# A change to a kernel

A Trainium2 kernel in Tile. Each change is traced through the code before it is run; then its result is given, and at the end why.

## The reference

~~~python
import jax, jax.numpy as jnp
from jax import lax
import numpy as np
D_MODEL = 2048
BATCH = 1
SEQ = 256
DEPTH = 1
CHUNK = 64
HEAD_DIM = 128
MIX_WIDTH = D_MODEL
N_HEADS_FOX = MIX_WIDTH // (2 * HEAD_DIM)
N_HEADS_SB = MIX_WIDTH // (2 * HEAD_DIM)
WIDTH_FOX = N_HEADS_FOX * HEAD_DIM
WIDTH_SB = N_HEADS_SB * HEAD_DIM
IN_COLS = 3 * WIDTH_FOX + N_HEADS_FOX + 3 * WIDTH_SB
D_FF = ((8 * D_MODEL // 3 + 255) // 256) * 256
CONV_WIDTH = 3
Q_BLOCK = 128
EPS = 1e-6
kernel_name = "fox_stickbreak_hybrid_convffn"
def rms_norm(x, g):
    x32 = x.astype(jnp.float32)
    y = x32 * lax.rsqrt(jnp.mean(x32 * x32, axis=-1, keepdims=True) + EPS)
    return (y * g.astype(jnp.float32)).astype(x.dtype)
def to_heads(t, n_heads):
    b, s, _ = t.shape
    return t.reshape(b, s, n_heads, HEAD_DIM).transpose(0, 2, 1, 3)
def from_heads(t):
    b, h, s, d = t.shape
    return t.transpose(0, 2, 1, 3).reshape(b, s, h * d)
def to_blocks(t):
    b, h, s = t.shape[:3]
    nb = s // Q_BLOCK
    t = t.reshape((b, h, nb, Q_BLOCK) + t.shape[3:])
    return jnp.moveaxis(t, 2, 0)
def from_blocks(t):
    nb, b, h, qb, d = t.shape
    return jnp.moveaxis(t, 0, 2).reshape(b, h, nb * qb, d)
def forgetting_attention(q, k, v, c):
    s_len = k.shape[2]
    scale = HEAD_DIM ** -0.5
    k_pos = jnp.arange(s_len)
    k32 = k.astype(jnp.float32)
    c32 = c.astype(jnp.float32)
    def block(args):
        qi, ci, bi = args
        logits = jnp.einsum('bhqd,bhkd->bhqk', qi.astype(jnp.float32), k32) * scale
        logits = logits + ci[..., None] - c32[:, :, None, :]
        q_pos = bi * Q_BLOCK + jnp.arange(Q_BLOCK)
        mask = k_pos[None, :] <= q_pos[:, None]
        logits = jnp.where(mask, logits, -jnp.inf)
        p = jax.nn.softmax(logits, axis=-1)
        return jnp.einsum('bhqk,bhkd->bhqd', p.astype(v.dtype), v)
    nb = s_len // Q_BLOCK
    out = lax.map(block, (to_blocks(q), to_blocks(c32), jnp.arange(nb)))
    return from_blocks(out)
def stick_breaking_attention(q, k, v):
    s_len = k.shape[2]
    scale = HEAD_DIM ** -0.5
    k_pos = jnp.arange(s_len)
    k32 = k.astype(jnp.float32)
    def block(args):
        qi, bi = args
        z = jnp.einsum('bhqd,bhkd->bhqk', qi.astype(jnp.float32), k32) * scale
        q_pos = bi * Q_BLOCK + jnp.arange(Q_BLOCK)
        mask = k_pos[None, :] < q_pos[:, None]
        log_beta = jax.nn.log_sigmoid(z)
        log_one_minus = jnp.where(mask, log_beta - z, 0.0)
        key_axis = log_one_minus.ndim - 1
        suffix = lax.cumsum(log_one_minus, axis=key_axis, reverse=True) - log_one_minus
        weights = jnp.where(mask, jnp.exp(log_beta + suffix), 0.0)
        return jnp.einsum('bhqk,bhkd->bhqd', weights.astype(v.dtype), v)
    nb = s_len // Q_BLOCK
    out = lax.map(block, (to_blocks(q), jnp.arange(nb)))
    return from_blocks(out)
def hybrid_mixer(h, w_in_l, b_forget_l, q_norm_l, k_norm_l, out_norm_fox_l, out_norm_sb_l, w_out_l):
    proj = h @ w_in_l
    splits = [WIDTH_FOX, 2 * WIDTH_FOX, 3 * WIDTH_FOX, 3 * WIDTH_FOX + N_HEADS_FOX,
              3 * WIDTH_FOX + N_HEADS_FOX + WIDTH_SB, 3 * WIDTH_FOX + N_HEADS_FOX + 2 * WIDTH_SB]
    qa, ka, va, fa, qb, kb, vb = jnp.split(proj, splits, axis=-1)
    qa = rms_norm(to_heads(qa, N_HEADS_FOX), q_norm_l)
    ka = rms_norm(to_heads(ka, N_HEADS_FOX), k_norm_l)
    log_f = jax.nn.log_sigmoid((fa + b_forget_l).astype(jnp.float32))
    c = jnp.cumsum(log_f, axis=1).transpose(0, 2, 1)
    out_a = forgetting_attention(qa, ka, to_heads(va, N_HEADS_FOX), c)
    out_b = stick_breaking_attention(to_heads(qb, N_HEADS_SB), to_heads(kb, N_HEADS_SB),
                                     to_heads(vb, N_HEADS_SB))
    merged = jnp.concatenate([rms_norm(from_heads(out_a), out_norm_fox_l),
                              rms_norm(from_heads(out_b), out_norm_sb_l)], axis=-1)
    return merged @ w_out_l
def conv_ffn(h, w_up_l, conv_w_l, conv_b_l, w_down_l):
    u = h @ w_up_l
    c = u.shape[-1]
    u = lax.conv_general_dilated(
        u, conv_w_l[:, None, :].astype(u.dtype), window_strides=(1,),
        padding=[(CONV_WIDTH - 1, 0)], dimension_numbers=('NWC', 'WIO', 'NWC'),
        feature_group_count=c) + conv_b_l
    gate, val = jnp.split(u, 2, axis=-1)
    return (jax.nn.silu(gate) * val) @ w_down_l
def setup_inputs(seed: int = 0) -> dict:
    key = jax.random.key(seed)
    ks = jax.random.split(key, 14)
    nrm = jax.random.normal
    f32 = jnp.float32
    return {
        "x": nrm(ks[0], (BATCH, SEQ, D_MODEL), f32),
        "attn_norm": 1.0 + 0.02 * nrm(ks[1], (DEPTH, D_MODEL), f32),
        "w_in": nrm(ks[2], (DEPTH, D_MODEL, IN_COLS), f32) * D_MODEL ** -0.5,
        "b_forget": 3.0 + 0.5 * nrm(ks[3], (DEPTH, N_HEADS_FOX), f32),
        "q_norm": 1.0 + 0.02 * nrm(ks[4], (DEPTH, HEAD_DIM), f32),
        "k_norm": 1.0 + 0.02 * nrm(ks[5], (DEPTH, HEAD_DIM), f32),
        "out_norm_fox": 1.0 + 0.02 * nrm(ks[6], (DEPTH, WIDTH_FOX), f32),
        "out_norm_sb": 1.0 + 0.02 * nrm(ks[7], (DEPTH, WIDTH_SB), f32),
        "w_out": nrm(ks[8], (DEPTH, MIX_WIDTH, D_MODEL), f32) * MIX_WIDTH ** -0.5,
        "ffn_norm": 1.0 + 0.02 * nrm(ks[9], (DEPTH, D_MODEL), f32),
        "w_up": nrm(ks[10], (DEPTH, D_MODEL, 2 * D_FF), f32) * D_MODEL ** -0.5,
        "conv_w": nrm(ks[11], (DEPTH, CONV_WIDTH, 2 * D_FF), f32) * CONV_WIDTH ** -0.5,
        "conv_b": 0.02 * nrm(ks[12], (DEPTH, 2 * D_FF), f32),
        "w_down": nrm(ks[13], (DEPTH, D_FF, D_MODEL), f32) * D_FF ** -0.5,
    }
def reference(x, attn_norm, w_in, b_forget, q_norm, k_norm, out_norm_fox, out_norm_sb,
              w_out, ffn_norm, w_up, conv_w, conv_b, w_down):
    for layer in range(DEPTH):
        h = rms_norm(x, attn_norm[layer])
        x = x + hybrid_mixer(h, w_in[layer], b_forget[layer], q_norm[layer], k_norm[layer],
                             out_norm_fox[layer], out_norm_sb[layer], w_out[layer])
        h = rms_norm(x, ffn_norm[layer])
        x = x + conv_ffn(h, w_up[layer], conv_w[layer], conv_b[layer], w_down[layer])
    return x
_drawn_inputs = setup_inputs
def setup_inputs(seed=0):
    import zlib
    import numpy as np
    out = dict(_drawn_inputs(seed))
    spreads = {}
    factors = {'q_norm': 6.291,
     'k_norm': 5.396,
     'out_norm_fox': 5.074,
     'out_norm_sb': 5.313,
     'ffn_norm': 4.844,
     'conv_b': 5.169}
    for name, (base, spread) in spreads.items():
        noise = np.random.default_rng([zlib.crc32(name.encode()), seed]).standard_normal(out[name].shape)
        drawn = base * np.exp(spread * noise) if base else spread * noise
        out[name] = __import__('jax').numpy.asarray(drawn.astype(out[name].dtype))
    for name, factor in factors.items():
        out[name] = (out[name] * factor).astype(out[name].dtype)
    return out
~~~

## The kernel

This version passes the check below. Parts that the changes do not touch are left out, as marked.

~~~python
# ... lines 1 to 5 stand in the diff
from concourse._compat import with_exitstack
F32 = mybir.dt.float32
F32R = mybir.dt.float32r
AF = mybir.ActivationFunctionType
ALU = mybir.AluOpType
AX = mybir.AxisListType
P = 128
D = 2048
S = 256
NT = S // P
KT = D // P
HD = 128
NH = 8
WF = NH * HD
IN_COLS = 6 * WF + NH
DFF = 5632
# ... lines 22 to 29 left out
AHEAD = 200
# ... lines 31 to 54 left out
):
# ... lines 56 to 59 left out
    wi, wo, wu, wd = w_in[0], w_out[0], w_up[0], w_down[0]
    const = ctx.enter_context(tc.tile_pool(name="const", bufs=1))
    big = ctx.enter_context(tc.tile_pool(name="big", bufs=1))
    small = ctx.enter_context(tc.tile_pool(name="small", bufs=4))
    psa = ctx.enter_context(tc.tile_pool(name="psa", bufs=2, space=bass.MemoryType.PSUM))
    psb = ctx.enter_context(tc.tile_pool(name="psb", bufs=2, space=bass.MemoryType.PSUM))
    def f32(t):
        return t.bitcast(F32)
    NC2 = 2 * NFT
    cs = const.tile([P, C_MF], F32, name="cs")
    prow = const.tile([50, P], F32, name="prow")
    bf = const.tile([P, NH], F32, name="bf")
    x2 = big.tile([P, NT, D], F32, name="x2", tag="x2")
    xt = [x2[:, t, :] for t in range(NT)]
# ... lines 74 to 78 left out
    def load_parameters(masks):
        r0 = KT
        for src, n in (
            (ffn_norm, KT), (out_norm_fox, NH), (out_norm_sb, NH), (q_norm, 1), (k_norm, 1)
        ):
            nc.sync.dma_start(prow[r0 : r0 + n, :], src[0].rearrange("(n p) -> n p", p=P))
# ... lines 85 to 87 left out
        nc.sync.dma_start(bf, b_forget.to_broadcast([P, NH]))
    def rsqrt(out_, ss, scale, n):
# ... lines 90 to 92 left out
        dve.tensor_scalar(a, ss, scale, EPS, op0=ALU.mult, op1=ALU.add)
        act.activation(y, a, AF.Ln)
        act.activation(y, y, AF.Exp, scale=-0.5)
        dve.tensor_tensor(u, a, y, op=ALU.mult)
        dve.tensor_tensor(u, u, y, op=ALU.mult)
        dve.tensor_scalar(u, u, -0.5, 1.5, op0=ALU.mult, op1=ALU.add)
        dve.tensor_tensor(out_, y, u, op=ALU.mult)
    pcol = const.tile([P, 50], F32, name="pcol")
    ga = const.tile([P, KT], F32, name="ga")
    g_ffn = pcol[:, KT : 2 * KT]
    g_fox, g_sb = pcol[:, 2 * KT : 2 * KT + NH], pcol[:, 2 * KT + NH : 2 * KT + 2 * NH]
    g_q, g_k = pcol[:, 48:49], pcol[:, 49:50]
    def columns(dst, rows, n):
# ... lines 106 to 112 stand in the diff
            for t in range(NT):
                nc.tensor.transpose(
                    ps[:, j, t * P : (t + 1) * P], xt[t][:, (k + j) * P : (k + j + 1) * P], ident
# ... lines 116 to 126 stand in the diff
        for t in tiles:
            junk = late.tile([P, 512], F32, name="junk", tag="raw", bufs=4)
            act.activation(junk, xt[t][:, c * 512 : (c + 1) * 512], AF.Square, accum_out=ss[:, t, c : c + 1])
    def token_factors(ss, n, diagonal=True):
        rstd = const.tile([P, NT], F32, name=f"rstd{n}")
        ssum = small.tile([P, NT], F32, name="ssum", tag="ssum")
        dve.tensor_reduce(ssum, ss, axis=AX.X, op=ALU.add)
        rsqrt(rstd, ssum, 1.0 / D, NT)
        dg = []
        for t in range(NT if diagonal else 0):
            dg.append(small.tile([P, P], F32, name="dg", tag="dg", bufs=2))
            dve.tensor_scalar(dg[t], ident, rstd[:, t : t + 1], None, op0=ALU.mult)
# ... lines 139 to 146 left out
    waiting, heads = deque(), deque()
    def step():
        for g in list(waiting)[:WINDOW]:
            if next(g, g) is g:
                waiting.remove(g)
        stepped = 0
        while stepped < min(WINDOW, len(heads)):
            g = heads[stepped]
            if next(g, g) is g:
                heads.remove(g)
            else:
                stepped += 1
    def finish():
        while waiting or heads:
            step()
    def load(src):
        raw = wraw.tile([P, 2048], F32, name="w_raw", tag="w_raw")
        a, b = src.shape[1:]
        nc.sync.dma_start(raw[:, : a * b].rearrange("p (a b) -> p a b", a=a), src)
        return raw
    def split(raw, a, b):
        hi = whi.tile([P, 2048], F32R, name="w_hi", tag="w_hi")
        lo = wlo.tile([P, 2048], F32R, name="w_lo", tag="w_lo")
        n = a * b
        act.copy(hi[:, :n], raw[:, :n])
        dve.tensor_tensor(lo[:, :n], raw[:, :n], f32(hi[:, :n]), op=ALU.subtract)
        return (
            hi[:, :n].rearrange("p (a b) -> p a b", a=a),
            lo[:, :n].rearrange("p (a b) -> p a b", a=a),
        )
    def weights(src, a, b):
        with tc.high_priority(offset=AHEAD):
            return split(load(src), a, b)
    def rows_of(w, k0, n, c0, cols):
        return w[k0 * P : (k0 + n) * P, c0 : c0 + cols].rearrange("(k p) c -> p k c", p=P)
    def in_three(accs, parts, n, lhs, starts, stops, more=False):
        hi, lo = parts
        order = [(i, l, hi) for i in range(n) for l in range(2)] + [(i, 0, lo) for i in range(n)]
        for j, (i, l, r) in enumerate(order):
            for t, o in enumerate(accs):
                nc.tensor.matmul(
                    o, lhs(i, l, t), r[:, i, :], start=starts and j == 0,
                    stop=stops and j == 3 * n - 1, skip_group_check=more,
# ... lines 190 to 196 stand in the diff
            in_three(
                [acc[:, t, :cols] for t in range(NT)], parts, 4,
# ... lines 199 to 215 stand in the diff
            for product in (low, high) if low_first else (high, low):
                for i in range(i0, i0 + n):
                    for j in range(2):
                        product(8 * kh + i, i, j)
    def feature_major(w, c0, pool, tag):
        acc = pool.tile([P, 2, 512], F32, name="pu", tag=tag)
        for kh in range(2):
            from_features(acc, weights(rows_of(w, 8 * kh, 8, c0, 2 * P), 8, 2 * P), kh, low_first=kh == 1)
            step()
        return acc
    def summed(pool, acc, tag, **kw):
        t2 = pool.tile([P, 2, S], F32, name="t2", tag=tag, **kw)
        with tc.high_priority(offset=2 * AHEAD):
            act.copy(t2, acc[:, :, S:])
            dve.tensor_tensor(t2, acc[:, :, :S], t2, op=ALU.add)
        return t2
    with ExitStack() as actx:
        at = actx.enter_context(tc.tile_pool(name="at", bufs=1))
        pss = actx.enter_context(tc.tile_pool(name="pss", bufs=2, space=bass.MemoryType.PSUM))
        tmp = actx.enter_context(tc.tile_pool(name="tmp", bufs=2))
        wraw = actx.enter_context(tc.tile_pool(name="wraw", bufs=3))
        whi = actx.enter_context(tc.tile_pool(name="whi", bufs=2))
# ... lines 238 to 244 stand in the diff
            ps = psb.tile([P, 4, P], F32, name="ps_h", tag="t")
            for h in range(4):
                nc.tensor.transpose(ps[:, h, :], rows[:, h * HD : (h + 1) * HD], ident)
            full, hi, lo = dst[t]
            for o in (full, hi):
                if o is not None:
                    act.activation(o, ps, AF.Identity, scale=scale)
            if lo is not None:
                dve.scalar_tensor_tensor(lo, ps, scale, f32(hi), op0=ALU.mult, op1=ALU.subtract)
        def fox_rows(acc, dst, g, steps=2):
            rows = []
            for t in range(NT):
                raw = late.tile([P, 512], F32, name="raw", tag="raw", bufs=4)
                scaled(raw, acc[:, t, :], t)
                rows.append(raw)
            for t in range(NT):
                raw = rows[t]
                r3 = raw.rearrange("p (h d) -> p h d", h=4)
                sq = late.tile([P, 512], F32, name="sq", tag="raw", bufs=4)
                dve.tensor_tensor(sq, raw, raw, op=ALU.mult)
                ss = small.tile([P, 4], F32, name="ss", tag="ss")
                dve.tensor_reduce(ss, sq.rearrange("p (h d) -> p h d", h=4), axis=AX.X, op=ALU.add)
                r = small.tile([P, 4], F32, name="r", tag="r")
                rsqrt(r, ss, 1.0 / HD, 4)
                dve.tensor_tensor(r3, r3, r.unsqueeze(2).to_broadcast([P, 4, HD]), op=ALU.mult)
            for _ in range(steps):
                yield
# ... lines 272 to 279 stand in the diff
            if len(done) == NH:
# ... lines 281 to 287 stand in the diff
            act.activation(o[:, 0, :], po, AF.Identity, scale=g[:, h : h + 1])
            dve.scalar_tensor_tensor(
                o[:, 1, :], po, g[:, h : h + 1], f32(o[:, 0, :]), op0=ALU.mult, op1=ALU.subtract
            )
            if h == 0:
                act.activation(ssq[group], po, AF.Square)
            else:
                sq = tmp.tile([P, S], F32, name="osq", tag="t1", bufs=3)
                act.activation(sq, po, AF.Square)
                dve.tensor_tensor(ssq[group], ssq[group], sq, op=ALU.add)
        zeros = at.tile([P, S], mybir.dt.bfloat16, name="zeros")
# ... lines 299 to 304 left out
        idle = pss.tile([P, S], F32, name="idle", tag="s")
        def keep_busy(n):
            for _ in range(n):
                nc.tensor.matmul(idle, zeros[:, :P], zeros, start=True, stop=True)
        ss1 = const.tile([P, NT, 4], F32, name="ss1")
        def opening():
            acc = psa.tile([P, NT, 512], F32, name="acc", tag="acc")
            pairs = [[(0, 1), (1, 1)]] + [[(0, 2)]] * 7
            raws, parts = [], []
            def load_w(c, which=None, queue=nc.sync):
                if c == len(raws):
                    raw = wraw.tile([P, 2048], F32, name="w_raw", tag="w_raw")
                    raws.extend([raw[:, :1024], raw[:, 1024:]])
                for i, n in [(which, 1)] if which is not None else [(0, 2)]:
                    queue.dma_start(
                        raws[c][:, i * 512 : (i + n) * 512].rearrange("p (a b) -> p a b", a=n),
                        rows_of(wi, 2 * c + i, n, 0, 512),
                    )
            def split_w(c):
                hi = whi.tile([P, 2048], F32R, name="w_hi", tag="w_hi")
                lo = wlo.tile([P, 2048], F32R, name="w_lo", tag="w_lo")
                parts.append([t[:, :1024].rearrange("p (a b) -> p a b", a=2) for t in (hi, lo)])
                for i, n in pairs[c]:
                    cols = slice(i * 512, (i + n) * 512)
                    if c == i == 0:
                        dve.tensor_copy(hi[:, cols], raws[c][:, cols])
                        for k in range(2):
                            transposed_split(k, ga, 1)
                    elif c == 1:
                        for j in range(2):
                            half = slice(512 * j, 512 * (j + 1))
                            dve.tensor_copy(hi[:, half], raws[c][:, half])
                        transposed_split(2, ga)
                    else:
                        act.copy(hi[:, cols], raws[c][:, cols])
                    dve.tensor_tensor(
                        lo[:, cols], raws[c][:, cols], f32(hi[:, cols]), op=ALU.subtract
                    )
            def multiply(c, i, n, high):
                hi, lo = (p[:, i : i + n] for p in parts[c])
                order = [(j, l, hi) for j in range(n) for l in range(2)] if high else [(j, 0, lo) for j in range(n)]
# ... lines 346 to 352 stand in the diff
            nc.scalar.dma_start(prow[:KT, :], attn_norm[0].rearrange("(n p) -> n p", p=P))
            act.preload_act_table_set("natural_log_exp_and_others")
            load_w(0, 0)
            load_w(0, 1, nc.scalar)
            load_x(2, 2)
            load_w(1, 0, nc.scalar)
            load_w(1, 1)
            load_x(4, 2)
            load_w(2)
            load_x(6, 2)
            load_w(3)
# ... lines 364 to 368 left out
            columns(ga, prow[:KT, :], KT)
            split_w(0)
            keep_busy(4)
            def behind(c):
# ... lines 373 to 377 left out
            behind(0)
# ... lines 379 to 381 left out
            for c in range(1, 8):
                if c < 7:
                    behind(c)
# ... lines 385 to 390 left out
            return acc
        with tc.high_priority(offset=AHEAD), tc.manual_schedule(
# ... lines 393 to 396 left out
        masks = at.tile([P, 2 * P], F32, name="masks")
        load_parameters(masks)
        rstd1, _ = token_factors(ss1, 1, diagonal=False)
# ... lines 400 to 403 left out
        go_on = at.tile([P, 3 * P], F32, name="go_on")
        nc.gpsimd.memset(go_on, 1.0)
        nc.gpsimd.memset(go_on[:, P - 1 : P], 0.0)
        gq = const.tile([P, 1], F32, name="gq")
        dve.tensor_scalar(gq, g_q, QSCALE, None, op0=ALU.mult)
        low = big.tile([P, 2, 16 * P], F32R, name="low", tag="x2")
# ... lines 410 to 412 left out
        def full_tile(name):
            return at.tile([P, 4, P], F32, name=name, tag="full", bufs=4)
        def high_tile(name):
            return at.tile([P, 4, S], F32R, name=name, tag="high", bufs=2)
        def fox_queries(half):
            hi, lo = (of_four(low[:, half, 4 * P * i : 4 * P * (i + 1)]) for i in range(2))
            return (full_tile(f"qA{half}"), None, None), (None, hi, lo)
        def fox_keys(half):
            hi, lo = high_tile(f"kA{half}"), of_four(low[:, half, 8 * P :])
            return (full_tile(f"kA{half}_0"), hi[:, :, :P], lo[:, :, :P]), (None, hi[:, :, P:], lo[:, :, P:]), (hi, lo)
        def of_parts(o, a, b, start, stop):
            for i, (j, k) in enumerate(((0, 0), (0, 1), (1, 0))):
                nc.tensor.matmul(o, a[j], b[k], start=start and i == 0, stop=stop and i == 2)
# ... lines 426 to 432 stand in the diff
            scaled(rest, acc[:, 1, :], 1)
            dve.scalar_tensor_tensor(
                lo, acc[:, 0, :], rstd1[:, 0:1], f32(hi), op0=ALU.mult, op1=ALU.subtract
            )
        lf = at.tile([P, NT, NH], F32, name="lf")
        for j in range(3):
            acc = project(2 * WF + 344 * j, 344)
            n = 344 if j < 2 else 336
            for t in range(NT):
                if j == 2:
                    dve.scalar_tensor_tensor(
                        lf[:, t, :], acc[:, t, 336:344], rstd1[:, t : t + 1], bf,
                        op0=ALU.mult, op1=ALU.add,
                    )
            values([v[:, 344 * j : 344 * j + n] for v in vA], acc[:, :, :n])
        c_of = at.tile([P, NT, NH], F32, name="c_of")
        minus_c = [at.tile([P, 4, S], F32, name=f"minus_c{i}", tag=f"minus_c{i}") for i in range(2)]
        dram = actx.enter_context(tc.tile_pool(name="dram", bufs=1, space=bass.MemoryType.DRAM))
        c_rows = dram.tile([NH, S], F32, name="c_rows")
        def gates():
            la = tmp.tile([P, NT, NH], F32, name="la", tag="la")
            act.activation(la, lf, AF.Abs)
            act.activation(la, la, AF.Exp, scale=-1.0)
            act.activation(la, la, AF.Ln, bias=1.0)
            dve.scalar_tensor_tensor(lf, lf, 0.0, la, op0=ALU.min, op1=ALU.subtract)
            yield
            pr = psb.tile([P, S], F32, name="pcr", tag="t")
            for t in range(NT):
                nc.tensor.transpose(pr[:NH, t * P : (t + 1) * P], lf[:, t, :], ident)
            sums = tmp.tile([P, S], F32, name="sums", tag="t1", bufs=3)
            dve.tensor_tensor_scan(
                sums[:NH], go_on[:NH, P:], pr[:NH], 0.0, op0=ALU.mult, op1=ALU.add
            )
            mine = tmp.tile([P, S], F32, name="mine", tag="t1", bufs=3)
            act.activation(mine[:NH], sums[:NH], AF.Identity, scale=-1.0)
            yield
            pc = psb.tile([P, NT, NH], F32, name="pc", tag="t")
            for t in range(NT):
                nc.tensor.transpose(pc[:, t, :], sums[:NH, t * P : (t + 1) * P], ident[:NH, :NH])
            dve.tensor_copy(c_of, pc)
            nc.gpsimd.dma_start(c_rows, mine[:NH])
# ... lines 474 to 476 left out
        waiting.append(gates())
        step()
# ... lines 479 to 490 left out
        def transposed_weights(e, name):
            pt = pss.tile([P, 3, P], F32, name="ps_p", tag="s")
# ... lines 493 to 496 left out
            act.copy(w[:, 0], pt0)
            act.copy(w1, pt[:, 2, :])
            dve.tensor_tensor(w[:, 1], pt0, f32(w[:, 0]), op=ALU.subtract)
            return w, w1
        def fox_head(h, qT, kT, first):
            while any(g in waiting for g in first):
                yield
            ps = pss.tile([P, 3, P], F32, name="ps_s", tag="s")
            s0, s1 = ps[:, 0, :], ps[:, 1:3, :].rearrange("p a b -> p (a b)")
# ... lines 506 to 508 left out
            scored.append(h)
# ... lines 510 to 532 left out
        for half in range(2):
            if half:
                qT = fox_queries(1)
                waiting.append(fox_rows(project(512, 512), qT, gq, 3))
# ... lines 537 to 540 left out
            waiting.append(fox_rows(project(WF + 512 * half, 512), kT, g_k))
            step()
            first = list(waiting)
            for h in range(4 * half, 4 * half + 4):
                heads.append(fox_head(h, qT, kT, first))
        B0 = 3 * WF + NH
        R1 = at.tile([P, S], F32, name="R1")
# ... lines 548 to 551 left out
        def sb_heads(c0, scale, parts):
            heads = []
            for i in range(0, 4, 2):
                acc = feature_major(wi, c0 + i * P, psa, "acc")
                t2 = summed(tmp, acc, "t2", bufs=1)
                dve.scalar_tensor_tensor(
                    t2, t2, scale, R1.unsqueeze(1).to_broadcast([P, 2, S]), op0=ALU.mult, op1=ALU.mult
                )
                full, hi, lo = parts(i)
                some = t2[:, :, S - hi.shape[2] :]
                act.copy(hi, some)
                act.copy(full, t2[:, :, :P])
                dve.tensor_tensor(lo, some, f32(hi), op=ALU.subtract)
                heads.extend((full[:, j, :], hi[:, j, :], lo[:, j, :]) for j in range(2))
            return heads
        def last_rows(name, n):
            return [late.tile([P, 4 * P], F32R, name=name, tag="raw", bufs=4) for _ in range(n)]
        def sb_queries(half):
            places = []
            def parts(i):
                if not places:
                    assert scored[:4] == [0, 1, 2, 3]
                    two = last_rows("q1_parts", 2) if half else [low[:, 0, 4 * P * j : 4 * P * (j + 1)] for j in (2, 3)]
                    places.extend((full_tile(f"qB{half}_0"), *(of_four(t) for t in two)))
                return tuple(o[:, i : i + 2, :] for o in places)
            return sb_heads(B0 + 512 * half, QSCALE, parts)
        def sb_keys(half):
            places = []
            def parts(i):
                if not places:
                    lows = last_rows("k1_low", 2) if half else [low[:, 0, 4 * P * j : 4 * P * (j + 1)] for j in range(2)]
                    places.extend((full_tile(f"kB{half}_0"), high_tile(f"kB{half}"), lows))
                full, hi, lows = places
                return full[:, i : i + 2, :], hi[:, i : i + 2, :], lows[i // 2].rearrange("p (h s) -> p h s", h=2)
            return sb_heads(B0 + WF + 512 * half, 1.0, parts)
        def backwards(t):
            n = t.shape[1]
            end = t[:, n - 1 :]
            return bass.AP(tensor=end.tensor, offset=end.offset, ap=[list(end.ap[0]), [-1, n]])
        def sb_head(h, qT, kT, v):
            (q0, *q), (k0, *k) = qT[h % 4], kT[h % 4]
            ps = pss.tile([P, 3, P], F32, name="ps_z", tag="s")
            zz = ps.rearrange("p a b -> p (a b)")
            nc.tensor.matmul(ps[:, 0, :], q0, k0, start=True, stop=False)
            of_parts(ps[:, 1:3, :].rearrange("p a b -> p (a b)"), q, k, False, True)
            scored.append(NH + h)
            e = tmp.tile([P, 3, P], F32, name="e", tag="pr")
            flat = e.rearrange("p a b -> p (a b)")
            act.activation(flat, zz, AF.Abs)
            act.activation(flat, flat, AF.Exp, scale=-1.0)
            act.activation(flat, flat, AF.Ln, bias=1.0)
# ... lines 603 to 606 left out
            dve.scalar_tensor_tensor(sp, zz, 0.0, flat, op0=ALU.max, op1=ALU.add)
            dve.tensor_tensor(diagonal, diagonal, limit2, op=ALU.min)
            dve.tensor_tensor_scan(
                backwards(after), backwards(go_on), backwards(sp), 0.0, op0=ALU.mult, op1=ALU.add
            )
            dve.tensor_tensor(flat, zz, after, op=ALU.subtract)
            act.activation(flat, flat, AF.Exp)
            diagonal = e[:, 0::2, :]
            dve.tensor_tensor(diagonal, diagonal, limit2, op=ALU.min)
            yield
            yield
            w, w1 = transposed_weights(e, "w")
            yield
# ... lines 620 to 628 stand in the diff
                heads.append(sb_head(h, qT, kT, v))
            acc = project(B0 + 2 * WF + 512 * half, 512)
            assert not half or not any(g in heads for g in earlier)
            v.extend(
                at.tile([P, 512], dt, name=f"{name}{half}", tag=tag, bufs=1)
                for name, dt, tag in (("vB", F32R, "vB"), ("vBlo", F32R, "minus_c0"), ("vBt1", F32, "vBt1"))
            )
# ... lines 636 to 650 stand in the diff
                    xt[:] = [x2[:, t, :] for t in range(NT)]
                    for t in range(NT):
                        nc.gpsimd.dma_start(xt[t], xf[t * P : (t + 1) * P, :])
                if c == 0:
                    pg = psb.tile([P, NT], F32, name="pg", tag="t")
                    for t in range(NT):
                        nc.tensor.matmul(
                            pg[:, t : t + 1], ssq[group][:, t * P : (t + 1) * P], ones[:, 0:1],
# ... lines 659 to 672 stand in the diff
    whi = ctx.enter_context(tc.tile_pool(name="whi2", bufs=3))
    wraw = ctx.enter_context(tc.tile_pool(name="wraw2", bufs=4))
    wsum = ctx.enter_context(tc.tile_pool(name="wsum", bufs=1))
    ff = ctx.enter_context(tc.tile_pool(name="ff", bufs=2))
    fu = ctx.enter_context(tc.tile_pool(name="fu", bufs=1))
    psf = ctx.enter_context(tc.tile_pool(name="psf", bufs=2, space=bass.MemoryType.PSUM))
    crow = ff.tile([NC2, 4, P], F32, name="crow", tag="val", bufs=1)
    nc.sync.dma_start(crow[:, :3, :], conv_w[0].rearrange("w (n p) -> n w p", p=P))
    nc.sync.dma_start(crow[:, 3, :], conv_b[0].rearrange("(n p) -> n p", p=P))
    up = [fu.tile([P, 2, 2 + S], F32, name=f"up{i}") for i in range(2)]
    for u in up:
# ... lines 684 to 691 left out
    def new_step(load, sums, prepare, matmuls, follow=None):
        steps.append((load, sums, prepare, matmuls, follow))
    class Part:
        def __init__(self, f_lo, f_hi):
            self.f_lo, self.f_hi = f_lo, f_hi
            self.pairs, self.gates, self.sums = [], [], []
    def convolved(ps, f0, tag, bufs):
        u = up[f0 // 2 % 2 ^ (f0 >= NFT)]
        yield
        t2 = ff.tile([P, 2, S], F32, name="t2", tag="t2")
        act.copy(t2, ps[:, :, S:])
        dve.tensor_tensor(t2, ps[:, :, :S], t2, op=ALU.add)
        R = tokens[0].unsqueeze(1).to_broadcast([P, 2, S])
        dve.tensor_tensor(u[:, :, 2:], t2, R, op=ALU.mult)
        yield
        yield
        a = ff.tile([P, 2, S], F32, name=tag, tag=tag, bufs=bufs)
        taps = [ff.tile([P, 2, S], F32, name="tap", tag="t2") for _ in range(2)]
        for j in range(2):
            f = f0 + j
            act.activation(
                a[:, j, :], u[:, j, 2:], AF.Identity,
                scale=ccol[:, 2, f : f + 1], bias=ccol[:, 3, f : f + 1],
            )
        for w in range(2):
            for j in range(2):
                f = f0 + j
                act.activation(
                    taps[w][:, j, :], u[:, j, w : w + S], AF.Copy, scale=ccol[:, w, f : f + 1]
                )
        yield
        for tap in taps:
            dve.tensor_tensor(a, a, tap, op=ALU.add)
        return a
    def gate_follows(part, ps, f0):
        a = yield from convolved(ps, f0, "gate", 4)
        yield
        act.activation(a, a, AF.Silu)
        part.gates.append(a)
    T5, S2, S4, T7 = (0, 1), (1, 1), (1, 0), (0, 0)
    def val_follows(part, ps, f0):
        a = yield from convolved(ps, NFT + f0, "val", 1)
        gate = part.gates[(f0 - part.f_lo) // 2]
        dve.tensor_tensor(gate, gate, a, op=ALU.mult)
        yield
        g2 = ff.tile([P, 2, 2, S], F32R, name="g2", tag="g2", bufs=7)
        act.copy(g2[:, 0], gate)
        yield
        dve.tensor_tensor(g2[:, 1], gate, f32(g2[:, 0]), op=ALU.subtract)
        part.pairs.append(g2)
        if part.f_hi == NFT:
            return
        half = (part.f_hi - part.f_lo) // 4
        n = len(part.pairs) - 1 - half
        if n >= 0:
            g1, g2 = part.gates[n], part.gates[n + half]
            a11, a21 = g1[:, :, :P], g1[:, :, P:]
            a12, a22 = g2[:, :, :P], g2[:, :, P:]
            dve.tensor_tensor(a11, a11, a21, op=ALU.subtract)
# ... lines 751 to 765 left out
    def up_pieces(part, f0, follows):
        c0 = f0 * P + (DFF if follows is val_follows else 0)
        cell = []
        def piece(kh):
# ... lines 770 to 774 left out
            def matmuls():
                if kh == 0:
                    cell.append(psa.tile([P, 2, 512], F32, name="pu", tag="acc"))
# ... lines 778 to 783 left out
    def added(c, ps, t, op=ALU.add, final=False, n=512):
        xs = xt[t][:, c : c + n]
        dve.tensor_tensor(xs, xs, ps, op=op)
# ... lines 787 to 789 left out
    def down_in_seven(part, c0, last_of_all):
        nk = (part.f_hi - part.f_lo) // 2
        w11, w12, w21, w22 = (
# ... lines 793 to 797 left out
        def of_sums(q):
            n, t = q
            return lambda i, p, _: part.sums[i // 2][:, p, n, i % 2, t * P : (t + 1) * P]
        def plus(into, src):
            nc.gpsimd.dma_start(
                mem[into][:, : nk * 512].rearrange("p (a b) -> p a b", a=nk), src, accum_op=ALU.add
            )
        def product(bank, new, lhs, weights, to, op=ALU.add, load_=None, sums=None, then=None):
            t, h = to
            def loads():
                for name, src in load_ or ():
                    mem[name] = load(src)
            def prepare():
                mem["parts", bank, to] = split(mem[weights], nk, 512)
                if then:
                    then()
            def matmuls():
                if new:
                    pool, tag = (psf, "a") if bank == "bank_a" else (psb, "t")
                    mem[bank] = pool.tile([P, 512], F32, name=bank, tag=tag)
                in_three([mem[bank]], mem["parts", bank, to], nk, lhs(), new, True, more=not new)
            new_step(
                loads, sums, prepare, matmuls,
                lambda: added(c0 + 512 * h, mem[bank], t, op),
            )
# ... lines 823 to 828 left out
        product(
            "bank_b", True, lambda: of_sums(T5), "w", (1, 1), load_=[("12", w12)],
            sums=first_sum, then=lambda: (plus("w", w22), plus("12", w22)),
# ... lines 832 to 846 left out
    def down_plain(part, c):
# ... lines 848 to 851 left out
        def piece(kh):
# ... lines 853 to 857 left out
            def product(some):
                hi, lo = mem["parts"]
                order = [(i, l, hi) for i in range(4) for l in range(2)] + [(i, 0, lo) for i in range(4)]
                for j, (i, l, r) in enumerate(order):
                    g = part.pairs[2 * kh + i // 2][:, :, i % 2]
                    for (t, c0, cols), o in some:
                        nc.tensor.matmul(
                            o, of_half(g, l, t), r[:, i, c0 : c0 + cols],
                            start=kh == 0 and j == 0, stop=kh == n - 1 and j == 11,
                        )
            def matmuls():
                if kh == 0 and ends:
                    for i, (_, _, cols) in enumerate(sizes):
                        pool, tag = ((psa, "acc"), (psf, "a"), (psb, "t"))[i]
                        cells.append(pool.tile([P, 512], F32, name="bank_a", tag=tag)[:, :cols])
                elif kh == 0:
                    acc = psa.tile([P, NT, 512], F32, name="acc", tag="acc")
# ... lines 875 to 886 left out
    for f_lo, f_hi in FFN_PARTS:
        part = Part(f_lo, f_hi)
# ... lines 889 to 911 left out
    for n in range(-LOAD, len(steps) + 8):
        def at(ahead, what):
            if 0 <= n + ahead < len(steps) and steps[n + ahead][what]:
                return steps[n + ahead][what]()
        with tc.high_priority(offset=2 * AHEAD) if n < 0 else nullcontext():
# ... lines 917 to 945 left out
def kernel(**inputs):
# ... lines 947 to 955 left out
    for name, a in given.items():
        arrays[f"in_{name}_dram"] = a
        args.append(nc.dram_tensor(f"in_{name}_dram", a.shape, _mybir.dt.from_np(a.dtype), kind="ExternalInput").ap())
    for i, (shape, dtype) in enumerate(_OUTS):
        dt = _mybir.dt.from_np(_np.dtype(dtype))
        args.append(nc.dram_tensor(f"out_{i}_dram", shape, dt, kind="ExternalOutput").ap())
# ... lines 962 to 966 left out
~~~

## The check

Each version is built for the chip and then run in the instruction-level simulator with its race detector on. The run must end, and the outputs must be finite and agree with the reference within bounds. A version can fail by a data race, a semaphore race, a deadlock, NaN or inf, wrong values, a read of memory that it has not written, or a refusal by the build. The simulator fills memory that was never written with NaN and refuses most reads of bytes that still belong to an earlier tile. Tile gives a tile its slot at its first write; tiles of one tag take their slots in the order in which the code first writes them, while other ready work may be reordered; a deadlock over slots is found when the kernel is built.

## Change 1, to the kernel above

~~~diff
--- before.py
+++ after.py
@@ -1,5 +1,6 @@
 from collections import deque
 from contextlib import ExitStack, nullcontext
+from itertools import chain
 import concourse.bass as bass
 import concourse.tile as tile
 from concourse import mybir
@@ -106,7 +107,12 @@
         pp = psb.tile([P, 512], F32, name="pp", tag="t")
         nc.tensor.transpose(pp[:, :n], rows, ident[:n, :n])
         dve.tensor_copy(dst, pp[:, :n])
-    hT = big.tile([P, KT, 2, S], F32R, name="hT")
+    hT = [None] * KT
+    def new_tokens(g):
+        t = big.tile([P, 4, 2, S], F32R, name=f"hT{g}", tag=f"hT{g}")
+        hT[4 * g : 4 * g + 4] = [t[:, i] for i in range(4)]
+    for g in range(4):
+        new_tokens(g)
     def transposed_split(k, g, n=2):
         ps = psb.tile([P, 2, S], F32, name="ps_x", tag="t")
         for j in range(n):
@@ -116,11 +122,11 @@
                 )
         for j in range(n):
             i = k + j
-            act.activation(hT[:, i, 0, :], ps[:, j, :], AF.Identity, scale=g[:, i : i + 1])
+            act.activation(hT[i][:, 0, :], ps[:, j, :], AF.Identity, scale=g[:, i : i + 1])
         for j in range(n):
             i = k + j
             dve.scalar_tensor_tensor(
-                hT[:, i, 1, :], ps[:, j, :], g[:, i : i + 1], f32(hT[:, i, 0, :]),
+                hT[i][:, 1, :], ps[:, j, :], g[:, i : i + 1], f32(hT[i][:, 0, :]),
                 op0=ALU.mult, op1=ALU.subtract,
             )
     def sums_of_squares(ss, c, tiles=range(NT)):
@@ -190,7 +196,7 @@
                 )
     def of_half(h, part, t):
         return h[:, part, t * P : (t + 1) * P]
-    def token_major(lhs, w, k0, nk, c0, cols):
+    def token_major(lhs, w, k0, nk, c0, cols, behind=iter(())):
         acc = psa.tile([P, NT, 512], F32, name="acc", tag="acc")
         for k in range(0, nk, 4):
             parts = weights(rows_of(w, k0 + k, 4, c0, cols), 4, cols)
@@ -199,17 +205,18 @@
                 lambda i, part, t: of_half(lhs(k + i), part, t), k == 0, k + 4 == nk,
             )
             step()
+            next(behind, None)
         return acc
     def from_features(acc, parts, kh, n=8, low_first=False):
         hi, lo = parts
         def high(k, i, j):
             nc.tensor.matmul(
                 acc[:, j, :], hi[:, i, j * P : (j + 1) * P],
-                hT[:, k].rearrange("p a b -> p (a b)"), start=k == 0, stop=low_first and k == KT - 1,
+                hT[k].rearrange("p a b -> p (a b)"), start=k == 0, stop=low_first and k == KT - 1,
             )
         def low(k, i, j):
             nc.tensor.matmul(
-                acc[:, j, S:], lo[:, i, j * P : (j + 1) * P], hT[:, k, 0, :],
+                acc[:, j, S:], lo[:, i, j * P : (j + 1) * P], hT[k][:, 0, :],
                 start=False, stop=not low_first and k == KT - 1,
             )
         for i0 in range(0, 8, n):
@@ -238,7 +245,7 @@
         wlo = actx.enter_context(tc.tile_pool(name="wlo", bufs=2))
         late = actx.enter_context(tc.tile_pool(name="late", bufs=1))
         def project(c0, cols):
-            return token_major(lambda k: hT[:, k], wi, 0, KT, c0, cols)
+            return token_major(lambda k: hT[k], wi, 0, KT, c0, cols)
         def scaled(dst, ps, t):
             act.activation(dst, ps, AF.Identity, scale=rstd1[:, t : t + 1])
         def to_heads(dst, rows, t, scale):
@@ -272,8 +279,9 @@
             for t in range(NT):
                 to_heads(dst, rows[t], t, g)
             yield
-        oT = [late.tile([P, 2, S], F32R, name=f"oT{h}") for h in range(NH)]
-        vA_low = late.tile([P, WF], F32R, name="vA_low", tag="two_heads")
+        oT_fox = late.tile([P, NH, 2, S], F32R, name="oT_fox")
+        oT = [oT_fox[:, h] for h in range(NH)]
+        vA_rest = late.tile([P, WF], F32, name="vA_rest", tag="two_heads")
         done = []
         ssq = [late.tile([P, S], F32, name=f"ssq{i}") for i in range(2)]
         def attended(po, h, g, group):
@@ -281,7 +289,7 @@
                 two = late.tile([P, 2, 2, S], F32R, name="oT89", tag="two_heads")
                 oT.extend([two[:, 0], two[:, 1]])
                 oT.extend(late.tile([P, 2, S], F32R, name=f"oT{i}") for i in range(NH + 2, 2 * NH - 4))
-                oT.extend(hT[:, KT - 4 + i] for i in range(4))
+                oT.extend(hT[KT - 4 + i] for i in range(4))
             done.append(group * NH + h)
             assert done[-1] == len(done) - 1
             o = oT[group * NH + h]
@@ -346,7 +354,7 @@
                 for m, (j, l, r) in enumerate(order):
                     for t in range(NT):
                         nc.tensor.matmul(
-                            acc[:, t, :], of_half(hT[:, 2 * c + i + j], l, t), r[:, j, :],
+                            acc[:, t, :], of_half(hT[2 * c + i + j], l, t), r[:, j, :],
                             start=high and c == i == m == 0, stop=not high and c == 7 and m == n - 1,
                         )
             load_x(0, 2)
@@ -426,7 +434,8 @@
         qT0 = fox_queries(0)
         waiting.append(fox_rows(acc_q0, qT0, gq, 4))
         step()
-        vA = (at.tile([P, WF], F32R, name="vA"), vA_low, at.tile([P, WF], F32, name="vA_t1"))
+        vA_parts = at.tile([P, 2, WF], F32R, name="vA", tag="vA")
+        vA = (vA_parts[:, 0], vA_parts[:, 1], vA_rest)
         def values(dst, acc):
             hi, lo, rest = dst
             scaled(hi, acc[:, 0, :], 0)
@@ -620,9 +629,26 @@
             while not v:
                 yield
             attended(weighted(v, slice((h % 4) * HD, (h % 4 + 1) * HD), (w, w1)), h, g_sb, 1)
+        in_order = tc.keep_in_program_order
+        blocks, sums = [], []
+        def block_sums():
+            full = at.tile([P, 2, 4, S], F32, name="oT_full", tag="vA")
+            blocks.append(full.rearrange("p a b s -> p (a b) s"))
+            in_order(dve.tensor_tensor(blocks[0], f32(oT_fox[:, :, 0, :]), f32(oT_fox[:, :, 1, :]), op=ALU.add))
+            a11, a21, a12, a22 = (full[:, h, :, t * P : (t + 1) * P] for h in range(2) for t in range(2))
+            in_order(dve.tensor_tensor(a11, a11, a21, op=ALU.subtract))
+            in_order(dve.tensor_tensor(a21, a21, a22, op=ALU.subtract))
+            in_order(dve.scalar_tensor_tensor(a22, a11, -1.0, a22, op0=ALU.mult, op1=ALU.subtract))
+            in_order(dve.tensor_tensor(a12, a12, a22, op=ALU.add))
+        def block_parts():
+            sums.extend(big.tile([P, NH, S], F32R, name="oT_sums", tag=f"hT{g}") for g in (1, 2))
+            in_order(act.copy(sums[0], blocks[0]))
+            in_order(dve.tensor_tensor(sums[1], blocks[0], f32(sums[0]), op=ALU.subtract))
         for half in range(2):
             qT = sb_queries(half)
             kT = sb_keys(half)
+            if half:
+                block_sums()
             v = []
             earlier = list(heads)
             for h in range(4 * half, 4 * half + 4):
@@ -636,15 +662,76 @@
             values(v, acc)
         ss2 = const.tile([P, NT, 4], F32, name="ss2")
         def next_rows(c):
+            if c < 3:
+                new_tokens(c)
             for k in range(4 * c, 4 * c + 4, 2):
                 transposed_split(k, g_ffn)
             yield
+        def residual(t, c, ps, factor):
+            xs = xt[t][:, c : c + 512]
+            dve.scalar_tensor_tensor(xs, ps, factor[:, t : t + 1], xs, op0=ALU.mult, op1=ALU.add)
+        def in_seven(c0, plus_rg, minus_rg):
+            w11, w12, w21, w22 = (rows_of(wo, 4 * h, 4, c0 + 512 * i, 512) for h in range(2) for i in range(2))
+            banks = {}
+            def of_heads(h, t):
+                return lambda i, part, _: of_half(oT[4 * h + i], part, t)
+            def of_sums(h, t):
+                return lambda i, part, _: sums[part][:, 4 * h + i, t * P : (t + 1) * P]
+            def plus(into, src):
+                with tc.high_priority(offset=AHEAD):
+                    nc.gpsimd.dma_start(
+                        into.rearrange("p (a b) -> p a b", a=4), src, accum_op=ALU.add
+                    )
+            def product(bank, lhs, parts, to, factor=plus_rg):
+                new = bank not in banks
+                if new:
+                    banks[bank] = pss.tile([P, 512], F32, name=bank, tag="s")
+                in_three([banks[bank]], parts, 4, lhs, new, True, more=not new)
+                residual(to[0], c0 + 512 * to[1], banks[bank], factor)
+            with tc.high_priority(offset=AHEAD):
+                x11 = load(w11)
+                x12 = big.tile([P, 2048], F32, name="x12", tag="hT0")
+                nc.sync.dma_start(x12.rearrange("p (a b) -> p a b", a=4), w12)
+                parts = split(x11, 4, 512)
+            block_parts()
+            w = at.tile([P, 2048], F32, name="w_sum", tag="vA")
+            in_order(dve.tensor_tensor(w, x11, x12, op=ALU.add))
+            product("bank_a", of_heads(0, 0), parts, (0, 0))
+            yield
+            product("bank_c", of_heads(1, 0), weights(w21, 4, 512), (0, 0))
+            yield
+            with tc.high_priority(offset=AHEAD):
+                parts = split(w, 4, 512)
+            plus(w, w22)
+            plus(x12, w22)
+            product("bank_b", of_sums(0, 1), parts, (1, 1))
+            yield
+            product("bank_b", of_sums(1, 0), weights(w22, 4, 512), (0, 1))
+            yield
+            with tc.high_priority(offset=AHEAD):
+                parts = split(w, 4, 512)
+            plus(w, w21)
+            product("bank_a", of_sums(1, 1), parts, (0, 1), minus_rg)
+            yield
+            with tc.high_priority(offset=AHEAD):
+                parts = split(x12, 4, 512)
+            product("bank_a", of_sums(0, 0), parts, (1, 1), minus_rg)
+            yield
+            with tc.high_priority(offset=AHEAD):
+                parts = split(w, 4, 512)
+            product("bank_a", of_heads(1, 1), parts, (1, 0))
         for group in range(2):
             rg = const.tile([P, NT], F32, name=f"rg{group}")
             if group == 1:
+                for _ in range(2):
+                    next(seven)
+                    step()
                 finish()
-            for c in range(4):
-                acc = token_major(lambda k: oT[group * NH + k], wo, group * NH, NH, 512 * c, 512)
+            for c in range(4 if group else 2):
+                acc = token_major(
+                    lambda k: oT[group * NH + k], wo, group * NH, NH, 512 * c, 512,
+                    seven if group else iter(()),
+                )
                 if group == c == 0:
                     assert scored[: NH + 4] == list(range(NH + 4))
                     x2 = big.tile([P, NT, D], F32, name="x2", tag="x2")
@@ -659,14 +746,18 @@
                             start=t == 0, stop=t == NT - 1,
                         )
                     rsqrt(rg, pg, 1.0 / WF, NT)
+                    if group == 0:
+                        minus_rg = const.tile([P, NT], F32, name="minus_rg")
+                        dve.tensor_scalar(minus_rg, rg, -1.0, None, op0=ALU.mult)
+                        seven = in_seven(1024, rg, minus_rg)
                 for t in range(NT):
-                    xs = xt[t][:, c * 512 : (c + 1) * 512]
-                    dve.scalar_tensor_tensor(
-                        xs, acc[:, t, :], rg[:, t : t + 1], xs, op0=ALU.mult, op1=ALU.add
-                    )
+                    residual(t, 512 * c, acc[:, t, :], rg)
                 if group == 1:
                     sums_of_squares(ss2, c)
-                    waiting.append(next_rows(c))
+                    if c == 1:
+                        waiting.append(chain(next_rows(0), next_rows(1)))
+                    elif c > 1:
+                        waiting.append(next_rows(c))
     rstd2, dg2 = token_factors(ss2, 2)
     ccol = const.tile([P, 4, NC2], F32, name="ccol")
     wlo = ctx.enter_context(tc.tile_pool(name="wlo2", bufs=3))
~~~

### Trace

1. The hunks, in order.
 - The import adds `chain`.
 - `hT` becomes four tiles, tags `hT0..hT3`, each 4·2·256·4 = 8 KiB.
 - `transposed_split`, `from_features`, `project`, `multiply` and `attended` index a list.
 - `token_major` gains `behind`.
 - `oT[0..7]` become slices of `oT_fox`. `vA_low` gives way to `vA_rest` (tag `two_heads`), and `vA_parts` takes tag `vA`.
 - `block_sums` and `block_parts` are new: tile `oT_full` on tag `vA`, `oT_sums` on `hT1` and `hT2`.
 - `next_rows` calls `new_tokens`. `residual` and `in_seven` are new: `x12` on `hT0`, `w_sum` on `vA`, banks on `pss` tag `s`.
 - Group 0 runs two column blocks plain; seven products cover columns 1024..2047. `chain` delays rows 0.

2. Space. `hT` stays 32 KiB, `oT_fox` is 16 KiB like eight 2 KiB tiles, `vA_parts` is 8 KiB in place of two 4 KiB tiles, and `two_heads` stays at 4 KiB. `oT_full`, `w_sum`, `x12` and each `oT_sums` are 8 KiB, equal to their tags. Only `minus_rg` is added, 8 bytes a partition. PSUM keeps 4 + 2 + 2 = 8 banks; a [128,512] fp32 bank is 2 KiB.

3. Is the left-hand algebra right? Call blocks A(t,h): A, B for token 0 and C, E for token 1. The generator runs h outer, t inner, so `a11, a21, a12, a22` are A, C, B, E. After the in-place operations: a11 = A−C; a21 = C−E; a22 = −(A−C)−E = C−A−E; a12 = B+C−A−E. Each reads its neighbours before they are overwritten, except a22, which wants the new a11.

4. Right-hand side. Let w11..w22 be a, b, c, d. `w` is a+b, then a+b+d after `plus(w, w22)`, then a+b+c+d after `plus(w, w21)`; `x12` becomes b+d. Each split of `w` is traced before the next `plus` to it.
 - Product 1: bank_a = Aa, into (0,0). Product 2: Bc, into (0,0). The sum Aa+Bc is right.
 - Products 3 and 4: bank_b = (C−E)(a+b) into (1,1), then plus (B+C−A−E)d into (0,1).
 - Product 5: bank_a = Aa+(C−A−E)(a+b+d), subtracted from (0,1): leaves A(a+b)+Bd−Aa = Ab+Bd.
 - Product 6: bank_a adds (A−C)(b+d), giving Ca−E(a+b+d); subtracted from (1,1): (C−E)(a+b)−Ca+E(a+b+d) = Cb+Ed.
 - Product 7: adds E(a+b+c+d), giving Ca+Ec into (1,0).
 All four blocks agree. `plus_rg` and `minus_rg` are bound when `in_seven` is called with group 0's `rg`, so the later rebinding of `rg` does not reach it.

5. Is the accumulation in PSUM legal after a stop and a read? `start=new` clears bits only for a bank's first product; later products pass `start=False` with `skip_group_check=more`. The Trainium skill's PSUM page says a matmul without the first flag adds where the bit is set, that the last flag has no observable effect, and that a synchronised read in mid-group is allowed. bank_a, bank_b and bank_c are separate whole-bank tiles, so no other group's start clears bank_a's bits.

6. Trip count of `seven`. It has six yields, hence seven segments. Two `next(seven)` precede `finish()`. `token_major` with nk = 8 calls `next(behind, None)` twice per block: c=0 runs segments 3 and 4, c=1 runs 5 and 6, c=2 runs 7 on its first trip, and later calls return None. `sums_of_squares(ss2, 2)` follows that call, so columns 1024.. are complete before they are squared. The shared default `iter(())` is always empty and harmless.

7. Does `next_rows(0)` take `hT0` while `x12` still has readers to come? `chain(...)` is appended after c=1. Its first run is the first `step()` of c=2, which precedes segment 7. `x12` is last read by `split(x12, 4, 512)` in segment 6, and `sums` by `of_sums(0, 0)` there. Segment 7 reads only `w` and `oT`. `next_rows(1)` comes one step later. So no old reader is traced after its slot's next tile. `next_rows(3)` reuses the `hT3` tile, which holds `oT[12..15]`, only after c=3's matmuls are traced.

8. `x12` is a DMA into `hT0` and `sums` write `hT1` and `hT2`; the last `project` has been traced by then. `oT[12..15]` alias only `hT3`, so group 1's operands survive.

9. Could the `s` slots jam? bank_a holds one of two from segment 1 to product 7, while `step()` and `finish()` still run heads. A head's `ps_z` is last read by `dve.tensor_tensor(flat, zz, after, ...)`, before `transposed_weights` asks for `pt`; `pt` ends with its copies. No printed head tile needs a second `s` tile for its release. bank_c ends with its residual. bank_b begins in segment 3, after `finish()`. Slots come from a free pool, so one rotating slot suffices. The pool of the `po` inside `weighted` is left out, but `po` comes after `pt` is copied.

10. Are all fox heads traced when `block_sums` reads `oT_fox` and takes `vA`? With a late head, `block_sums` would read an unwritten region of `oT_fox`. After the last fox head is appended come 8 + 4 steps in half 0 and 8 more in half 1, twenty in all. `assert done[-1] == len(done) - 1` forces fox heads ahead of stick-breaking ones, and the existing assertion wants all earlier heads gone four steps after this point. A stick-breaking head has at least three yields of its own. `WINDOW` and the fox yields are left out, so this is strongly suggested but not proved.

11. `vA_rest` in `two_heads` is replaced by `oT89` when `len(done) == NH`, after all eight fox heads have traced their products. Readers are therefore all earlier.

12. Do slots of `w_raw` and `vA` form a cycle? `x11` is held until `w = x11 + x12`. That needs `vA` from `oT_full`, which `block_parts` releases after its two reads, which need only fox outputs and `hT1`/`hT2`. None waits for a later `w_raw` tile.

13. Operands. `plus` is an accumulating DMA on gpsimd, fp32 to fp32, the queue that the skill's DMA page requires. Two accumulates into `w` have a split between them, and the tile dependencies order them. `sums` are F32R written by ACT and DVE, as in `split`. `tc.keep_in_program_order` is not shown elsewhere; its existence is not settled here.

14. Weighing: the algebra, slot ends and trip counts close. The riskiest access is `block_sums` reading `oT_fox` and taking `vA`, closed as far as the print shows by the step count and the `done` order. A pass is expected; the residual risk is a slot deadlock or an early read there.

Verdict before the run: it passes the check (chance of passing: 80 in 100).

### Result

The version passed the check.

## Why change 1 passed

A near version gave wrong values:

~~~text
output 0 (1, 256, 2048): relative error 1.016e+00 (under 2e-2 is asked for); farthest at (0, 208, 1398): -79.05367279052734 for 21.95572853088379
~~~

From that version to this one (the hunks that bear on the fault; one other is left out):

~~~diff
--- before.py
+++ after.py
@@ -630,7 +630,24 @@
                 yield
             attended(weighted(v, slice((h % 4) * HD, (h % 4 + 1) * HD), (w, w1)), h, g_sb, 1)
+        in_order = tc.keep_in_program_order
+        blocks, sums = [], []
+        def block_sums():
+            full = at.tile([P, 2, 4, S], F32, name="oT_full", tag="vA")
+            blocks.append(full.rearrange("p a b s -> p (a b) s"))
+            in_order(dve.tensor_tensor(blocks[0], f32(oT_fox[:, :, 0, :]), f32(oT_fox[:, :, 1, :]), op=ALU.add))
+            a11, a21, a12, a22 = (full[:, h, :, t * P : (t + 1) * P] for h in range(2) for t in range(2))
+            in_order(dve.tensor_tensor(a11, a11, a21, op=ALU.subtract))
+            in_order(dve.tensor_tensor(a21, a21, a22, op=ALU.subtract))
+            in_order(dve.scalar_tensor_tensor(a22, a11, -1.0, a22, op0=ALU.mult, op1=ALU.subtract))
+            in_order(dve.tensor_tensor(a12, a12, a22, op=ALU.add))
+        def block_parts():
+            sums.extend(big.tile([P, NH, S], F32R, name="oT_sums", tag=f"hT{g}") for g in (1, 2))
+            in_order(act.copy(sums[0], blocks[0]))
+            in_order(dve.tensor_tensor(sums[1], blocks[0], f32(sums[0]), op=ALU.subtract))
         for half in range(2):
             qT = sb_queries(half)
             kT = sb_keys(half)
+            if half:
+                block_sums()
             v = []
             earlier = list(heads)
@@ -651,15 +668,4 @@
                 transposed_split(k, g_ffn)
             yield
-        full = at.tile([P, 2, 4, S], F32, name="oT_full", tag="vA")
-        flat = full.rearrange("p a b s -> p (a b) s")
-        dve.tensor_tensor(flat, f32(oT_fox[:, :, 0, :]), f32(oT_fox[:, :, 1, :]), op=ALU.add)
-        (a11, a21), (a12, a22) = ((full[:, h, :, t * P : (t + 1) * P] for t in range(2)) for h in range(2))
-        dve.tensor_tensor(a11, a11, a21, op=ALU.subtract)
-        dve.tensor_tensor(a21, a21, a22, op=ALU.subtract)
-        dve.scalar_tensor_tensor(a22, a11, -1.0, a22, op0=ALU.mult, op1=ALU.subtract)
-        dve.tensor_tensor(a12, a12, a22, op=ALU.add)
-        sums = [big.tile([P, NH, S], F32R, name="oT_sums", tag=f"hT{g}") for g in (1, 2)]
-        act.copy(sums[0], flat)
-        dve.tensor_tensor(sums[1], flat, f32(sums[0]), op=ALU.subtract)
         def residual(t, c, ps, factor):
             xs = xt[t][:, c : c + 512]
~~~

The place most easily broken is the naming of the four blocks for the seven-product scheme. With A, C the two token halves of heads 0–3 and B, E those of heads 4–7, the products need a11 = A−C, a21 = C−E, a22 = C−A−E, a12 = B+C−A−E. The passing line `a11, a21, a12, a22 = (... for h in range(2) for t in range(2))` is one flat generator: each slice is taken while its own `h` is current.

The near version nests generators: `(a11, a21), (a12, a22) = ((full[:, h, ...] for t in range(2)) for h in range(2))`. Unpacking exhausts the outer generator first, so both inner ones then read `h` = 1. This is Python's late binding, read from the code. a11 and a12 are both B, a21 and a22 both E. The four operations then leave A and C unchanged, E−B in E's place and 0 in B's. `of_sums(0, 1)` yields C, `of_sums(1, 0)` 0, `of_sums(1, 1)` E−B and `of_sums(0, 0)` A.

Every value is finite and written, so only the comparison objects: relative error 1.016e+00. The message names no block, and the output has passed the feed-forward part. The moved code and `in_order` are not needed to explain it; neither was run alone.

On a chip. No chip run of this version is shown, and a pass in the simulator leaves that open.

The trace in hindsight. The forecast was right. Step 3 decided it: "The generator runs h outer, t inner" is exactly what the near version lost, and with step 4 it gives the right four output blocks. One sentence of step 3 is false: a22 is not the only exception, because a12 also reads an overwritten neighbour, the new a22; the formulas of that step already use it, so its results stand. Recounted: six yields and seven segments; segments 3 and 4 in c=0, 5 and 6 in c=1, 7 in c=2; twenty steps from 8 + 4 + 8; eight PSUM banks. Step 9 leaned on the unseen pool of `po`, step 10 on the unseen `WINDOW` and fox yields, step 13 on the unseen `tc.keep_in_program_order`. The pass settles for this build and simulator run that the call exists, that no slot deadlock occurs and that the fox heads are written before `block_sums` reads them.

To carry over. When a change names several blocks of a tile by unpacking generators, evaluate the unpacking by hand: an inner generator that uses the outer loop's variable sees its last value once the outer one is exhausted. Then carry the resulting views through the in-place operations.
